# A change to a kernel

A Trainium2 kernel in raw Bass. Each change is traced through the code before it is run; then its result is given, and at the end why.

## The inputs

From the reference program:

~~~python
D_MODEL = 1024
BATCH = 1
SEQ = 512
DEPTH = 1
HEAD_DIM = 64
N_HEADS = D_MODEL // HEAD_DIM
MIX_WIDTH = N_HEADS * HEAD_DIM
N_HEADS_MOBA = N_HEADS // 4
N_HEADS_SB = N_HEADS // 4
N_HEADS_DIL = N_HEADS - N_HEADS_MOBA - N_HEADS_SB
MOBA_BLOCK = 256
MOBA_TOPK = 3
MOBA_QCHUNK = 32
SB_QBLOCK = 128
DIL_CONFIGS = ((128, 1), (512, 4), (2048, 16))
N_GROUPS = 4
EXPERTS_PER_GROUP = 4
MOE_TOPK = 2
D_EXPERT = D_MODEL // 4
NORM_EPS = 1e-6
NEG_INF = -1e30
kernel_name = "hymba_moba_stickbreak_dilated_hmoe"
_drawn_inputs = setup_inputs
def setup_inputs(seed: int = 0) -> dict:
    key = jax.random.key(seed)
    ks = jax.random.split(key, 16)
    f32 = jnp.float32
    D = D_MODEL
    def nrm(k, shape, scale):
        return jax.random.normal(k, shape, f32) * scale
    return {
        "x": nrm(ks[0], (BATCH, SEQ, D), 1.0),
        "ln1_g": 1.0 + nrm(ks[1], (DEPTH, D), 0.02),
        "w_in": nrm(ks[2], (DEPTH, D, 3 * MIX_WIDTH), D ** -0.5),
        "mix_norm_g": 1.0 + nrm(ks[3], (DEPTH, MIX_WIDTH), 0.02),
        "w_out": nrm(ks[4], (DEPTH, MIX_WIDTH, D), MIX_WIDTH ** -0.5),
        "ln2_g": 1.0 + nrm(ks[5], (DEPTH, D), 0.02),
        "w_group_router": nrm(ks[6], (DEPTH, D, N_GROUPS), D ** -0.5),
        "b_group_router": nrm(ks[7], (DEPTH, N_GROUPS), 0.01),
        "w_expert_router": nrm(ks[8], (DEPTH, N_GROUPS, D, EXPERTS_PER_GROUP), D ** -0.5),
        "b_expert_router": nrm(ks[9], (DEPTH, N_GROUPS, EXPERTS_PER_GROUP), 0.01),
        "w_gate": nrm(ks[10], (DEPTH, N_GROUPS, EXPERTS_PER_GROUP, D, D_EXPERT), D ** -0.5),
        "w_up": nrm(ks[11], (DEPTH, N_GROUPS, EXPERTS_PER_GROUP, D, D_EXPERT), D ** -0.5),
        "w_down": nrm(ks[12], (DEPTH, N_GROUPS, EXPERTS_PER_GROUP, D_EXPERT, D), D_EXPERT ** -0.5),
        "final_norm_g": 1.0 + nrm(ks[13], (D,), 0.02),
    }
def setup_inputs(seed=0):
    import zlib
    import numpy as np
    out = dict(_drawn_inputs(seed))
    spreads = {}
    factors = {'mix_norm_g': 3.708,
     'ln2_g': 3.196,
     'b_group_router': 8.0,
     'b_expert_router': 7.798,
     'final_norm_g': 2.746}
    for name, (base, spread) in spreads.items():
        noise = np.random.default_rng([zlib.crc32(name.encode()), seed]).standard_normal(out[name].shape)
        drawn = base * np.exp(spread * noise) if base else spread * noise
        out[name] = __import__('jax').numpy.asarray(drawn.astype(out[name].dtype))
    for name, factor in factors.items():
        out[name] = (out[name] * factor).astype(out[name].dtype)
    return out
~~~

## The kernel

This version passes the check below. Parts that the changes do not touch are left out, as marked.

~~~python
import concourse.bass as bass
from concourse import mybir
from contextlib import ExitStack
P = 128
SEQ, D = 512, 1024
HEADS, HD = 16, 64
TILES = SEQ // P
KC = D // P
PAIRS = HEADS // 2
SOFT_PAIRS = 6
GROUPS, PER_GROUP = 4, 4
EXPERTS = GROUPS * PER_GROUP
DE = D // 4
RC = DE // P
ROUTES = GROUPS + EXPERTS
TOPK = 2
SLOT_TURNS = SEQ // P
EPS = 1e-6
NEG = -1e30
UNITS = 2 * TILES
SETS = 4
EXPERT_TURNS = EXPERTS // SETS
WORDS = KC * 2 * DE + RC * D
COLS = SLOT_TURNS * EXPERTS
BIG = 1 << 20
SLOPES = [2.0 ** (-8.0 * (i + 1) / 4) for i in range(4)] + [2.0 ** (-8.0 * (i + 1) / 8) for i in range(8)]
MIX_GROUPS = [(0, 2), (2, 6), (6, 8)]
class Tally:
    def __init__(self, eng, sem):
        self.eng, self.sem, self.n, self.offset = eng, sem, 0, None
    def now(self):
        return self.n if self.offset is None else self.offset + self.n
    def mark(self, ins):
        ins.then_inc(self.sem, 1)
        self.n += 1
        return self.now()
    def wait(self, value=None):
        self.eng.wait_ge(self.sem, self.now() if value is None else value)
    def step(self, ins):
        self.mark(ins)
        self.wait()
    def enter(self, turn, per):
        self.first, self.per, self.offset = self.n, per, turn * per
    def leave(self, turns):
        assert self.n - self.first == self.per, (self.n - self.first, self.per)
        self.n, self.offset = self.first + turns * self.per, None
def decoder_layer(nc, x, gain1, w_qkv, gain_mix, w_out, gain2, w_route, b_route, w_expert, gain_final, out):
    F32, I32 = mybir.dt.float32, mybir.dt.int32
    U32 = mybir.dt.uint32
    ALU, ACT = mybir.AluOpType, mybir.ActivationFunctionType
    ctx = ExitStack()
    with ctx:
        def sb(name, shape, dt=F32):
            return ctx.enter_context(nc.sbuf_tensor(name, shape, dt))
        def sem(name):
            return ctx.enter_context(nc.semaphore(name))
        x_rows = sb("x_rows", [P, TILES, D])
# ... lines 58 to 60 left out
        wo = mixer_w[:, :].rearrange("p (c n) -> p c n", c=PAIRS)
        attn = sb("attn", [P, WORDS])
        o_all = sb("o_all", [P, PAIRS, SEQ])
        wide = sb("wide", [P, 2 * TILES * SEQ])
        at = [0]
        def part(region, words):
            at[0] += words
            return region[:, at[0] - words:at[0]]
        prob = part(attn, 4 * SEQ).rearrange("p (r n) -> p r n", r=4)
        qT, kT = part(attn, SEQ), part(attn, SEQ)
        v_tok = part(attn, SEQ).rearrange("p (j d) -> p j d", j=TILES)
        bias = part(attn, 2 * SEQ).rearrange("p (a n) -> p a n", a=2)
        log_count = part(attn, 2 * SEQ).rearrange("p (a n) -> p a n", a=2)
        neg_dist = part(attn, SEQ)
        assert at[0] <= WORDS
        probT = wide[:, :].rearrange("p (a j q) -> p a j q", a=2, j=TILES)
        SB_W = [SEQ - P * j for j in range(TILES)]
        SB_AT = [sum(SB_W[:j]) for j in range(TILES)]
        sb_n = sum(SB_W)
        vT = sb("vT", [P, SEQ])
        soft = [wide[:, a * sb_n:(a + 1) * sb_n] for a in range(2)]
        stick = [wide[:, 2 * sb_n:3 * sb_n], attn[:, 0:sb_n]]
        h_rows = o_all[:, :, :].rearrange("p c t -> p (c t)").rearrange("p (t d) -> p t d", t=TILES)
        h2_rows = wide[:, :].rearrange("p (t d) -> p t d", t=TILES)
        ident, ones = sb("ident", [P, P]), sb("ones", [P, P])
        neg_tri, neg_ones, before = sb("neg_tri", [P, P]), sb("neg_ones", [P, P]), sb("before", [P, P])
        slope = sb("slope", [P, 2 * SOFT_PAIRS])
        dist_i = wide[:, 0:SEQ].bitcast(I32)
        mod_i = wide[:, SEQ:2 * SEQ].bitcast(I32)
        hits, count = wide[:, 2 * SEQ:3 * SEQ], wide[:, 3 * SEQ:4 * SEQ]
        gain_m = sb("gain_m", [P, PAIRS])
        wr = sb("wr", [P, KC, ROUTES])
        br = sb("br", [1, ROUTES])
        ss = sb("ss", [P, TILES])
        var, rs, nt = sb("var", [P, TILES]), sb("rs", [P, TILES]), sb("nt", [P, TILES])
# ... lines 96 to 122 left out
        with ExitStack() as projecting:
            def split(name, shape):
                return [projecting.enter_context(nc.sbuf_tensor(f"{name}_{part}", shape, mybir.dt.float32r))
                        for part in ("high", "low")]
            hT = split("hT", [P, KC, SEQ])
            w_even, w_odd = split("w_even", [P, KC, P]), split("w_odd", [P, KC, P])
            w_raw = projecting.enter_context(nc.sbuf_tensor("w_raw", [P, 2, KC, P], F32))
# ... lines 130 to 147 left out
        bank = [ctx.enter_context(nc.psum_tensor(f"bank{i}", [P, 512], F32)) for i in range(8)]
        S, T, O_BANK, PQ, PK, PV = bank[0:2], bank[2:4], bank[4], bank[5], bank[6], bank[7]
        h2_dram = nc.dram_tensor("h2_dram", [SEQ, D], F32).ap()
        y_dram = nc.dram_tensor("y_dram", [SEQ * TOPK, D], F32).ap()
        x_in, gain_in, small_in = [sem(f"x_in{t}") for t in range(TILES)], sem("gain_in"), sem("small_in")
# ... lines 153 to 155 left out
        wo_in, hT_high = sem("wo_in"), sem("hT_high")
# ... lines 157 to 161 left out
        q_done, k_done, v_done = sem("q_done"), sem("k_done"), sem("v_done")
        qk_ready, vT_ready, v_turned, v_ready = sem("qk_ready"), sem("vT_ready"), sem("v_turned"), sem("v_ready")
        score_done, biased, exp_done, normed = sem("score_done"), sem("biased"), sem("exp_done"), sem("normed")
        prob_turned, probT_ready, pv_done, o_ready = sem("prob_turned"), sem("probT_ready"), sem("pv_done"), sem("o_ready")
        z_done, abs_done, ln_done, soft_ready = sem("z_done"), sem("abs_done"), sem("ln_done"), sem("soft_ready")
        stick_sum, stick_exp, stick_ready = sem("stick_sum"), sem("stick_exp"), sem("stick_ready")
        sq_ready, sq_summed, root_ready, y_ready = sem("sq_ready"), sem("sq_summed"), sem("root_ready"), sem("y_ready")
        root_in = sem("root_in")
        mixed, x1_ready, h2_ready, h2_stored = sem("mixed"), sem("x1_ready"), sem("h2_ready"), sem("h2_stored")
        turned2, h2T_ready, routed, logits_ready = sem("turned2"), sem("h2T_ready"), sem("routed"), sem("logits_ready")
# ... lines 172 to 182 left out
        def _(sp):
            for t in range(TILES):
                sp.dma_start(x_rows[:, t, :], x[t * P:(t + 1) * P, :]).then_inc(x_in[t], 16)
            sp.dma_start(gain_row[:, :], gain1.partition_broadcast(P)).then_inc(gain_in, 16)
            def load_w(n, w):
                sp.dma_start(w_whole[w], w_qkv[n, :, w * KC * P:(w + 1) * KC * P]
                             .rearrange("p (c m) -> p c m", c=KC)).then_inc(w_in[w], 16)
# ... lines 190 to 192 left out
            load_w(0, 2)
            sp.dma_start(gain_m[:, :], gain_mix).then_inc(small_in, 16)
            sp.dma_start(wr[:, :, :], w_route.rearrange("p (c n) -> p c n", c=KC)).then_inc(small_in, 16)
            sp.dma_start(br[:, :], b_route).then_inc(small_in, 16)
            sp.dma_start(wo, w_out.rearrange("p (c n) -> p c n", c=PAIRS)).then_inc(wo_in, 16)
            sp.dma_start(sets[0], w_expert[0]).then_inc(expert_in[0], 16)
            sp.wait_ge(rows_ready, TILES)
            sp.dma_start(gain_row[:, :], gain2.partition_broadcast(P)).then_inc(gain_in, 16)
            with sp.Fori(1, PAIRS) as n:
# ... lines 202 to 206 left out
                load_w(n, 2)
            sp.wait_ge(v_done, PAIRS)
            sp.dma_start(sets[1], w_expert[1]).then_inc(expert_in[1], 16)
            sp.wait_ge(mixed, TILES * 2)
            sp.dma_start(sets[2], w_expert[2]).then_inc(expert_in[2], 16)
            sp.dma_start(sets[3], w_expert[3]).then_inc(expert_in[3], 16)
            for t in range(TILES):
# ... lines 214 to 278 left out
            def gather(it, b):
                own.step(pool.tensor_copy(gather_at[:, b:b + 1], slot_of[:, bass.ds(it * SETS + b, 1)]))
                if not isinstance(it, int):
                    pool.tensor_tensor(pool_tick[:, b:b + 1], ones[0:1, 0:1], ones[0:1, 0:1], ALU.add)
                pool.indirect_dma_start(out=x_slot[:, b, :], out_offset=None, in_=h2_dram,
                                        in_offset=bass.IndirectOffsetOnAxis(ap=gather_at[:, b:b + 1].bitcast(U32), axis=0),
                                        bounds_check=last_token, oob_is_err=False).then_inc(gathered[b], 16)
            def scatter(it, b):
                pool.wait_ge(y0_copied, it * SETS + b + 1)
                pool.wait_ge(y1_copied, it * SETS + b + 1)
                own.step(pool.tensor_copy(scatter_at[:, b:b + 1], slot_to[:, bass.ds(it * SETS + b, 1)]))
                pool.tensor_tensor(pool_tick[:, SETS + b:SETS + b + 1], ones[0:1, 0:1], ones[0:1, 0:1], ALU.add)
                pool.indirect_dma_start(out=y_dram, out_offset=bass.IndirectOffsetOnAxis(ap=scatter_at[:, b:b + 1].bitcast(U32), axis=0),
                                        in_=y_slot[:, b, :], in_offset=None,
                                        bounds_check=last_row, oob_is_err=False).then_inc(scattered[b], 16)
# ... lines 294 to 302 left out
        def _(pe):
# ... lines 304 to 311 left out
            def project(n, w, dst, done):
                pe.wait_ge(w_low[w], n + 1)
                terms = ((0, 0), (1, 0), (0, 1))
                for c in range(KC):
                    for k, (of_w, of_h) in enumerate(terms):
                        mm = pe.matmul(dst[:, :], w_split[w][of_w][:, c, :], hT[of_h][:, c, :],
                                       start=(c + k == 0), stop=(c == KC - 1 and k == 2))
                mm.then_inc(done, 1)
            def turn_v(n):
                pe.wait_ge(vT_ready, n + 1)
                for j in range(TILES):
                    mm = pe.transpose(PV[:, j * P:(j + 1) * P], vT[:, j * P:(j + 1) * P], ident[:, :])
                mm.then_inc(v_turned, 1)
# ... lines 325 to 327 left out
            def scores(n, u):
                a, i = divmod(u, TILES)
                w = (i + 1) * P
                if u >= 2:
                    pe.wait_ge(biased, n * UNITS + (u - 1))
                h = slice(a * HD, (a + 1) * HD)
                pe.matmul(S[u % 2][:, 0:w], qT[h, i * P:w], kT[h, 0:w], start=True, stop=True).then_inc(score_done, 1)
            def turn(n, u):
                a, i = divmod(u, TILES)
                pe.wait_ge(normed, n * UNITS + (u + 1))
                if u >= 2:
                    pe.wait_ge(probT_ready, n * UNITS + (u - 1))
                for j in range(i + 1):
                    mm = pe.transpose(T[u % 2][:, j * P:(j + 1) * P], prob[:, u % 4, j * P:(j + 1) * P], ident[:, :])
                mm.then_inc(prob_turned, 1)
            def values(n, a, src, ready):
                ready()
                pe.wait_ge(v_ready, n + 1)
                if a == 0:
                    pe.wait_ge(o_ready, n + 1)
                for j in range(TILES):
                    mm = pe.matmul(O_BANK[a * HD:(a + 1) * HD, j * P:SEQ], v_tok[:, j, a * HD:(a + 1) * HD], src(j),
                                   start=(j == 0), stop=(j == TILES - 1), skip_group_check=True)
                mm.then_inc(pv_done, 1)
            with pe.Fori(0, SOFT_PAIRS) as n:
                pe.wait_ge(qk_ready, 2 * n + 2)
                for u in range(UNITS):
                    scores(n, u)
# ... lines 356 to 361 left out
                    if u == 6:
                        values(n, 0, lambda j: probT[:, 0, j, j * P:SEQ],
                               lambda: pe.wait_ge(probT_ready, n * UNITS + TILES))
                project(n + 1, 0, PQ, q_done)
                turn(n, UNITS - 2)
                project(n + 1, 1, PK, k_done)
                turn(n, UNITS - 1)
                values(n, 1, lambda j: probT[:, 1, j, j * P:SEQ],
                       lambda: pe.wait_ge(probT_ready, n * UNITS + UNITS))
            Z = bank[0:4]
            def stick_z(n, a):
                g = 2 * (n - SOFT_PAIRS) + a
                h = slice(a * HD, (a + 1) * HD)
                for j in reversed(range(TILES)):
                    if g >= 1:
                        pe.wait_ge(stick_exp, (g - 1) * TILES + TILES - j)
                    pe.matmul(Z[j][:, 0:SB_W[j]], kT[h, j * P:(j + 1) * P], qT[h, j * P:SEQ], start=True, stop=False,
                              skip_group_check=True).then_inc(z_done, 1)
            def stick_tail(n, a):
                g = 2 * (n - SOFT_PAIRS) + a
                for j in reversed(range(TILES)):
                    pe.wait_ge(soft_ready, g * TILES + TILES - j)
                    for jj in reversed(range(j, TILES)):
                        mm = pe.matmul(Z[j][:, (jj - j) * P:SB_W[j]], (neg_tri if jj == j else neg_ones)[:, :],
                                       soft[a][:, SB_AT[jj]:SB_AT[jj] + SB_W[jj]], start=False, stop=(jj == j),
                                       skip_group_check=True)
                    mm.then_inc(stick_sum, 1)
            for n in range(SOFT_PAIRS, PAIRS):
                g = 2 * (n - SOFT_PAIRS)
                pe.wait_ge(qk_ready, 2 * n + 2)
                stick_z(n, 0)
                project(n, 2, PV, v_done)
                stick_tail(n, 0)
                turn_v(n)
                stick_z(n, 1)
                if n + 1 < PAIRS:
                    project(n + 1, 0, PQ, q_done)
                    project(n + 1, 1, PK, k_done)
                for a in range(2):
                    if a == 1:
                        stick_tail(n, 1)
                    values(n, a, lambda j, a=a: stick[a][:, SB_AT[j]:SB_AT[j] + SB_W[j]],
                           lambda a=a, g=g: pe.wait_ge(stick_ready, (g + a + 1) * TILES))
            for g, (lo, hi) in enumerate(MIX_GROUPS):
                for n in range(lo, hi):
                    pe.wait_ge(sq_ready, n + 1)
                    mm = pe.matmul(bank[g][:, :], ones[:, :], probT[:, n // TILES, n % TILES, :], start=(n == lo), stop=(n == hi - 1))
                mm.then_inc(sq_summed, 1)
            def turn_h2(t):
                pe.wait_ge(h2_ready, t + 1)
                for c in range(KC):
                    if c % 4 == 0 and t:
                        pe.wait_ge(h2T_ready, 2 * t - 1 + c // 4)
                    mm = pe.transpose(S[c // 4][:, (c % 4) * P:(c % 4 + 1) * P], h2_rows[:, t, c * P:(c + 1) * P], ident[:, :])
                    if c % 4 == 3:
                        mm.then_inc(turned2, 1)
            def route(t):
                o = bank[2][:, t * ROUTES:(t + 1) * ROUTES]
                pe.matmul(o, ones[0:1, :], br[:, :], start=True, stop=False)
                for c in range(KC):
                    if c % 4 == 0:
                        pe.wait_ge(h2T_ready, 2 * t + 1 + c // 4)
                    mm = pe.matmul(o, h2T[:, t % 2, c, :], wr[:, c, :], start=False, stop=(c == KC - 1))
                mm.then_inc(routed, 1)
            pe.wait_ge(wo_in, 16)
            pe.wait_ge(small_in, 48)
            pe.wait_ge(y_ready, PAIRS)
            for t in range(TILES):
                for half in range(2):
                    m = 2 * t + half
                    if m >= 2:
                        pe.wait_ge(x1_ready, m - 1)
                    for n in range(PAIRS):
                        mm = pe.matmul(bank[4 + m % 2][:, :], o_all[:, n, t * P:(t + 1) * P], wo[:, n, half * 512:(half + 1) * 512],
                                       start=(n == 0), stop=(n == PAIRS - 1))
                    mm.then_inc(mixed, 1)
                    if t and half == 0:
                        turn_h2(t - 1)
                if t:
                    route(t - 1)
            turn_h2(TILES - 1)
            route(TILES - 1)
            pe.wait_ge(member_ready, 1)
# ... lines 445 to 458 left out
            XT, GU, AT, Y = bank[0:2], bank[2:4], bank[4], bank[5:7]
            def turn_rows(it, b):
                pe.wait_ge(gathered[b], it * 16 + 16)
                for c in range(KC):
                    if c % 4 == 0 and not (isinstance(it, int) and it + b == 0):
                        pe.wait_ge(xT_ready, it * (2 * SETS) + 2 * b - 1 + c // 4)
                    mm = pe.transpose(XT[c // 4][:, (c % 4) * P:(c % 4 + 1) * P], x_slot[:, b, c * P:(c + 1) * P], ident[:, :])
                mm.then_inc(xT_done, 1)
            def gate_up(it, b, half):
                w = sets[b][:, 0:KC * 2 * DE].rearrange("p (c f) -> p c f", c=KC)
                if half == 0:
                    pe.wait_ge(expert_in[b], it * 16 + 16)
                    if not (isinstance(it, int) and b < 2):
                        pe.wait_ge(act_ready, it * SETS + b - 1)
                pe.wait_ge(xT_ready, it * (2 * SETS) + 2 * b + half + 1)
                for c in range(half * 4, half * 4 + 4):
                    mm = pe.matmul(GU[b % 2][:, :], xT[:, b % 2, c, :], w[:, c, :], start=(c == 0), stop=(c == KC - 1))
                if half:
                    mm.then_inc(gu_done, 1)
            def turn_act(it, b):
                pe.wait_ge(act_ready, it * SETS + b + 1)
                for c in range(RC):
                    mm = pe.transpose(AT[:, c * P:(c + 1) * P], act_t[:, 3, c * P:(c + 1) * P], ident[:, :])
                mm.then_inc(actT_done, 1)
            def down(it, b):
                w = sets[b][:, KC * 2 * DE:].rearrange("p (c d) -> p c d", c=RC)
                pe.wait_ge(actT_ready, it * SETS + b + 1)
                for half in range(2):
                    if not (isinstance(it, int) and it * SETS + b == 0):
                        pe.wait_ge((y0_copied, y1_copied)[half], it * SETS + b)
                    for c in range(RC):
                        mm = pe.matmul(Y[half][:, :], actT[:, b % 2, c, :], w[:, c, half * 512:(half + 1) * 512],
                                       start=(c == 0), stop=(c == RC - 1))
                    mm.then_inc(y_done, 1)
            def expert_step(it, b, first=False):
                before = (it, b - 1) if b else (it - 1, SETS - 1)
                gate_up(it, b, 0)
                if not first:
                    turn_act(*before)
                gate_up(it, b, 1)
                turn_rows(*((it, b + 1) if b + 1 < SETS else (it + 1, 0)))
                if not first:
                    down(*before)
# ... lines 502 to 513 left out
        def _(act):
            own = Tally(act, act_own)
            act.preload_act_table_set("natural_log_exp_and_others")
            def root(v, r, wait, done):
                wait()
                own.step(act.activation(r, v, ACT.Ln))
                act.activation(r, r, ACT.Exp, scale=-0.5).then_inc(done, 1)
            for t in range(TILES):
                act.wait_ge(x_in[t], 16)
                act.activation(h_rows[:, t, :], x_rows[:, t, :], ACT.Square, accum_out=ss[:, t:t + 1]).then_inc(squares_done, 1)
            root(var[:, :], rs[:, :], lambda: act.wait_ge(root_in, 1), root_ready)
            def split_high(n, w):
                act.wait_ge(w_in[w], n * 16 + 16)
                if w == 2:
                    act.wait_ge(q_done, n + 1)
                elif not isinstance(n, int) or n:
                    act.wait_ge((v_done, k_done)[w], n)
                act.activation(w_split[w][0][:, :, :], w_whole[w], ACT.Copy).then_inc(w_high[w], 1)
            split_high(0, 0)
            split_high(0, 1)
            for c in range(KC):
                act.wait_ge(turned, c + 1)
                act.activation(hT[0][:, c, :], S[c % 2][:, :], ACT.Copy).then_inc(hT_high, 1)
            act.wait_ge(count_ready, 1)
            act.activation(log_count[:, 1, :], count, ACT.Ln).then_inc(count_ready, 1)
            def evac_q(n):
                act.wait_ge(q_done, n + 1)
                act.activation(qT, PQ[:, :], ACT.Copy, scale=HD ** -0.5).then_inc(qk_ready, 1)
            def evac_k(n):
                act.wait_ge(k_done, n + 1)
                act.activation(kT, PK[:, :], ACT.Copy).then_inc(qk_ready, 1)
            evac_q(0)
            split_high(0, 2)
            evac_k(0)
            def exponent(n, u):
                a, i = divmod(u, TILES)
                w = (i + 1) * P
                act.wait_ge(biased, n * UNITS + (u + 1))
                act.activation(prob[:, u % 4, 0:w], prob[:, u % 4, 0:w], ACT.Exp, bias=neg_max[:, u:u + 1], scale=-1.0,
                               accum_out=den[:, u:u + 1]).then_inc(exp_done, 1)
            def store_T(n, u):
                a, i = divmod(u, TILES)
                act.wait_ge(prob_turned, n * UNITS + (u + 1))
                act.activation(probT[:, a, 0:i + 1, i * P:(i + 1) * P],
                               T[u % 2][:, 0:(i + 1) * P].rearrange("p (j q) -> p j q", q=P), ACT.Copy).then_inc(probT_ready, 1)
            with act.Fori(0, SOFT_PAIRS) as n:
                for u in range(UNITS):
                    exponent(n, u)
                    if u >= 2:
                        store_T(n, u - 2)
                    if u in (4, 5):
                        split_high(n + 1, u - 4)
                evac_q(n + 1)
                split_high(n + 1, 2)
                store_T(n, UNITS - 2)
                evac_k(n + 1)
                store_T(n, UNITS - 1)
            for n in range(SOFT_PAIRS, PAIRS):
                for a in range(2):
                    g = 2 * (n - SOFT_PAIRS) + a
                    for j in reversed(range(TILES)):
                        cols = stick[a][:, SB_AT[j]:SB_AT[j] + SB_W[j]]
                        act.wait_ge(z_done, g * TILES + TILES - j)
                        if g >= 2:
                            act.wait_ge(pv_done, 2 * SOFT_PAIRS + g - 1)
                        own.step(act.activation(cols, bank[j][:, 0:SB_W[j]], ACT.Abs))
                        own.step(act.activation(cols, cols, ACT.Exp, scale=-1.0))
                        act.activation(cols, cols, ACT.Ln, bias=1.0).then_inc(ln_done, 1)
                    for j in reversed(range(TILES)):
                        cols = stick[a][:, SB_AT[j]:SB_AT[j] + SB_W[j]]
                        act.wait_ge(stick_sum, g * TILES + TILES - j)
                        act.activation(cols, bank[j][:, 0:SB_W[j]], ACT.Exp).then_inc(stick_exp, 1)
                    if a == 0 and n + 1 < PAIRS:
                        split_high(n + 1, 0)
                        split_high(n + 1, 1)
                    if a == 1 and n + 1 < PAIRS:
                        evac_q(n + 1)
                        split_high(n + 1, 2)
                        evac_k(n + 1)
            for n in range(PAIRS):
                act.wait_ge(o_ready, n + 2)
                if n == 0:
                    act.wait_ge(pv_done, 2 * PAIRS)
                act.activation(probT[:, n // TILES, n % TILES, :], o_all[:, n, :], ACT.Square).then_inc(sq_ready, 1)
            for g in range(3):
                root((kT, qT, bias[:, 0, :])[g], prob[:, g, :],
                     lambda g=g: act.wait_ge(root_in, 2 + g), root_ready)
            def evac_h2T(t):
                for half in range(2):
                    act.wait_ge(turned2, 2 * t + half + 1)
                    act.activation(h2T[:, t % 2, 4 * half:4 * half + 4, :],
                                   bank[half][:, :].rearrange("p (c s) -> p c s", c=4), ACT.Copy).then_inc(h2T_ready, 1)
            for t in range(TILES):
                act.wait_ge(x1_ready, 2 * t + 2)
                act.activation(h2_rows[:, t, :], x_rows[:, t, :], ACT.Square, accum_out=ss[:, t:t + 1]).then_inc(squares_done, 1)
                root(var[:, t:t + 1], rs[:, t:t + 1], lambda: act.wait_ge(root_in, 5 + t), root_ready)
                if t:
                    evac_h2T(t - 1)
# ... lines 612 to 621 left out
            def evac_xT(it, b):
                act.wait_ge(xT_done, it * SETS + b + 1)
                for half in range(2):
                    act.activation(xT[:, b % 2, 4 * half:4 * half + 4, :],
                                   bank[half][:, :].rearrange("p (c s) -> p c s", c=4), ACT.Copy).then_inc(xT_ready, 1)
            def silu_exp(it, b):
                act.wait_ge(gu_done, it * SETS + b + 1)
                if not (isinstance(it, int) and it * SETS + b == 0):
                    act.wait_ge(act_ready, it * SETS + b)
                act.activation(act_t[:, 0, :], bank[2 + b % 2][:, 0:DE], ACT.Exp, scale=-1.0).then_inc(sig_ready, 1)
            def evac_actT(it, b):
                act.wait_ge(actT_done, it * SETS + b + 1)
                act.activation(actT[:, b % 2, :, :], bank[4][:, 0:DE].rearrange("p (c s) -> p c s", c=RC),
                               ACT.Copy).then_inc(actT_ready, 1)
            def evac_y0(it, b):
                act.wait_ge(y_done, it * (2 * SETS) + 2 * b + 1)
                if not isinstance(it, int):
                    act.wait_ge(scattered[b], it * 16)
                act.activation(y_slot[:, b, 0:512], bank[5][:, :], ACT.Copy).then_inc(y0_copied, 1)
            def expert_step(it, b, first=False):
                before = (it, b - 1) if b else (it - 1, SETS - 1)
                if not first:
                    evac_actT(*before)
                silu_exp(it, b)
                evac_xT(*((it, b + 1) if b + 1 < SETS else (it + 1, 0)))
                if not first:
                    evac_y0(*before)
# ... lines 649 to 662 left out
        def _(dve):
            own = Tally(dve, dve_own)
            roots = [0]
            def variance(v, total, n):
                dve.tensor_scalar(v, total, 1.0 / n, EPS, ALU.mult, ALU.add).then_inc(root_in, 1)
            def refine(v, r, tmp):
                roots[0] += 1
                dve.wait_ge(root_ready, roots[0])
                own.step(dve.tensor_tensor(tmp, r, r, ALU.mult))
                own.step(dve.tensor_tensor(tmp, tmp, v, ALU.mult))
                own.step(dve.tensor_scalar(tmp, tmp, -0.5, 1.5, ALU.mult, ALU.add))
                own.step(dve.tensor_tensor(r, r, tmp, ALU.mult))
# ... lines 675 to 682 left out
            def split_low(n, w):
                high, low = w_split[w]
                dve.wait_ge(w_high[w], n + 1)
                dve.tensor_tensor(low[:, :, :], w_whole[w], high[:, :, :].bitcast(F32), ALU.subtract).then_inc(w_low[w], 1)
# ... lines 687 to 703 left out
            def evac_vT(n):
                dve.wait_ge(v_done, n + 1)
                dve.tensor_copy(vT[:, :], PV[:, :]).then_inc(vT_ready, 1)
            def evac_v(n):
                dve.wait_ge(v_turned, n + 1)
                dve.tensor_copy(v_tok[:, :, :], PV[:, :].rearrange("p (j d) -> p j d", j=TILES)).then_inc(v_ready, 1)
            def bias_scores(n, u):
                a, i = divmod(u, TILES)
                w = (i + 1) * P
                dve.wait_ge(score_done, n * UNITS + (u + 1))
                dve.memset(dve_tick[:, u:u + 1], 0.0)
                dve.tensor_tensor_reduce(out=prob[:, u % 4, 0:w], in0=S[u % 2][:, 0:w], in1=bias[:, a, SEQ - w:SEQ],
                                         scale=-1.0, scalar=3e38, op0=ALU.add, op1=ALU.min,
                                         accum_out=neg_max[:, u:u + 1]).then_inc(biased, 1)
            def normalise(n, u):
                a, i = divmod(u, TILES)
                w = (i + 1) * P
                dve.wait_ge(exp_done, n * UNITS + (u + 1))
                own.step(dve.reciprocal(rden[:, u:u + 1], den[:, u:u + 1]))
                dve.tensor_scalar(prob[:, u % 4, 0:w], prob[:, u % 4, 0:w], rden[:, u:u + 1], None, ALU.mult).then_inc(normed, 1)
            def evac_o(n):
                dve.wait_ge(pv_done, 2 * n + 2)
                if isinstance(n, int):
                    dst = o_all[:, n, :]
                else:
                    dst = o_all[:, bass.ds(n, 1), :].rearrange("p a t -> p (a t)")
                dve.tensor_copy(dst, O_BANK[:, :]).then_inc(o_ready, 1)
            with dve.Fori(0, SOFT_PAIRS) as n:
                own.enter(n, 2 + UNITS)
# ... lines 733 to 749 left out
                split_low(n + 1, 2)
                evac_o(n)
            own.leave(SOFT_PAIRS)
            for n in range(SOFT_PAIRS, PAIRS):
                for a in range(2):
                    g = 2 * (n - SOFT_PAIRS) + a
                    for j in reversed(range(TILES)):
# ... lines 757 to 760 left out
                        diag = soft[a][:, SB_AT[j]:SB_AT[j] + P]
                        dve.tensor_tensor(diag, diag, before[:, :], ALU.mult).then_inc(soft_ready, 1)
                    if a == 0:
                        evac_vT(n)
                        evac_v(n)
                        if n + 1 < PAIRS:
                            split_low(n + 1, 0)
                            split_low(n + 1, 1)
                if n + 1 < PAIRS:
                    split_low(n + 1, 2)
                evac_o(n)
            dve.wait_ge(small_in, 48)
            for g, (lo, hi) in enumerate(MIX_GROUPS):
                v = (kT, qT, bias[:, 0, :])[g]
                dve.wait_ge(sq_summed, g + 1)
                variance(v, bank[g][:, :], (hi - lo) * P)
                dve.wait_ge(root_in, 2 + g)
                refine(v, prob[:, g, :], bias[:, 1, :])
                for n in range(lo, hi):
                    dve.scalar_tensor_tensor(out=o_all[:, n, :], in0=o_all[:, n, :], scalar=gain_m[:, n:n + 1],
                                             in1=prob[:, g, :], op0=ALU.mult, op1=ALU.mult).then_inc(y_ready, 1)
            for t in range(TILES):
                for half in range(2):
                    cols = x_rows[:, t, half * 512:(half + 1) * 512]
                    dve.wait_ge(mixed, 2 * t + half + 1)
                    dve.tensor_tensor(cols, bank[4 + half][:, :], cols, ALU.add).then_inc(x1_ready, 1)
                dve.wait_ge(squares_done, TILES + t + 1)
                variance(var[:, t:t + 1], ss[:, t:t + 1], D)
                dve.wait_ge(root_in, 5 + t)
                refine(var[:, t:t + 1], rs[:, t:t + 1], nt[:, t:t + 1])
                dve.wait_ge(gain_in, 32)
                dve.scalar_tensor_tensor(out=h2_rows[:, t, :], in0=x_rows[:, t, :], scalar=rs[:, t:t + 1], in1=gain_row[:, :],
                                         op0=ALU.mult, op1=ALU.mult).then_inc(h2_ready, 1)
            def best(lo):
                for t in range(lo, lo + TILES):
                    own.mark(dve.max(out=top[:, t, :], in_=pad[:, t, :]))
                own.wait()
                for t in range(lo, lo + TILES):
                    own.mark(dve.max_index(out=top_i[:, t, :], in_max=top[:, t, :], in_values=pad[:, t, :]))
                own.wait()
                own.step(dve.tensor_copy(idx_f[:, lo:lo + TILES, :], top_i[:, lo:lo + TILES, 0:2]))
# ... lines 802 to 806 left out
            best(0)
            dve.tensor_scalar(gsm[:, 0, :], top[:, 0:TILES, 0], -1.0, None, ALU.mult).then_inc(gate_in, 1)
            own.step(dve.tensor_tensor(pick[:, :, :], iota[:, 0:GROUPS].unsqueeze(1).to_broadcast([P, TILES, GROUPS]),
                                       idx_f[:, 0:TILES, 0:1].to_broadcast([P, TILES, GROUPS]), ALU.is_equal))
# ... lines 811 to 869 left out
            def swiglu(it, b):
                gu = bank[2 + b % 2]
                dve.wait_ge(sig_ready, it * SETS + b + 1)
                own.step(dve.tensor_scalar(act_t[:, 1, :], act_t[:, 0, :], 1.0, None, ALU.add))
                own.step(dve.reciprocal(act_t[:, 1, :], act_t[:, 1, :]))
                own.step(dve.tensor_tensor(act_t[:, 2, :], gu[:, 0:DE], act_t[:, 1, :], ALU.mult))
                dve.tensor_tensor(act_t[:, 3, :], gu[:, DE:2 * DE], act_t[:, 2, :], ALU.mult).then_inc(act_ready, 1)
            def evac_y1(it, b):
                dve.wait_ge(y_done, it * (2 * SETS) + 2 * b + 2)
                if not isinstance(it, int):
                    dve.wait_ge(scattered[b], it * 16)
                dve.tensor_copy(y_slot[:, b, 512:1024], bank[6][:, :]).then_inc(y1_copied, 1)
            def expert_step(it, b, first=False):
                swiglu(it, b)
                if not first:
                    evac_y1(*((it, b - 1) if b else (it - 1, SETS - 1)))
# ... lines 886 to 910 left out
def kernel(x, ln1_g, w_in, mix_norm_g, w_out, ln2_g, w_group_router, b_group_router, w_expert_router,
# ... lines 912 to 936 left out
    args = [nc.dram_tensor(n, a.shape, mybir.dt.float32, kind="ExternalInput").ap() for n, a in arrays.items()]
    out = nc.dram_tensor("out", (SEQ, D), mybir.dt.float32, kind="ExternalOutput").ap()
# ... lines 939 to 942 left out
~~~

## The check

Each version is built for the chip and then run in the instruction-level simulator with its race detector on. The run must end, and the outputs must be finite and agree with the reference within bounds. A version can fail by a data race, a semaphore race, a deadlock, NaN or inf, wrong values, a read of memory that it has not written, or a refusal by the build. The simulator fills memory that was never written with NaN and refuses most reads of bytes that still belong to an earlier tile.

## Change 1, to the kernel above

~~~diff
--- before.py
+++ after.py
@@ -25,6 +25,9 @@
 BIG = 1 << 20
 SLOPES = [2.0 ** (-8.0 * (i + 1) / 4) for i in range(4)] + [2.0 ** (-8.0 * (i + 1) / 8) for i in range(8)]
 MIX_GROUPS = [(0, 2), (2, 6), (6, 8)]
+MIX_STEPS = [(g, t, half) for g in range(3) for t in range(TILES) for half in range(2)]
+MIX_BANKS = [5 + m % 2 if m < 4 * TILES else 3 + m % 4 for m in range(6 * TILES)]
+FILLS = [0, 3, 8, 11, 4 * TILES]
 class Tally:
     def __init__(self, eng, sem):
         self.eng, self.sem, self.n, self.offset = eng, sem, 0, None
@@ -78,6 +81,7 @@
         SB_AT = [sum(SB_W[:j]) for j in range(TILES)]
         sb_n = sum(SB_W)
         vT = sb("vT", [P, SEQ])
+        squares = [bias[:, 0, :], bias[:, 1, :], log_count[:, 0, :], log_count[:, 1, :], neg_dist, attn[:, sb_n:sb_n + SEQ]]
         soft = [wide[:, a * sb_n:(a + 1) * sb_n] for a in range(2)]
         stick = [wide[:, 2 * sb_n:3 * sb_n], attn[:, 0:sb_n]]
         h_rows = o_all[:, :, :].rearrange("p c t -> p (c t)").rearrange("p (t d) -> p t d", t=TILES)
@@ -89,6 +93,7 @@
         mod_i = wide[:, SEQ:2 * SEQ].bitcast(I32)
         hits, count = wide[:, 2 * SEQ:3 * SEQ], wide[:, 3 * SEQ:4 * SEQ]
         gain_m = sb("gain_m", [P, PAIRS])
+        mix_var, mix_root, mix_tmp = (sb(n, [P, 3 * TILES]) for n in ("mix_var", "mix_root", "mix_tmp"))
         wr = sb("wr", [P, KC, ROUTES])
         br = sb("br", [1, ROUTES])
         ss = sb("ss", [P, TILES])
@@ -165,7 +170,7 @@
         prob_turned, probT_ready, pv_done, o_ready = sem("prob_turned"), sem("probT_ready"), sem("pv_done"), sem("o_ready")
         z_done, abs_done, ln_done, soft_ready = sem("z_done"), sem("abs_done"), sem("ln_done"), sem("soft_ready")
         stick_sum, stick_exp, stick_ready = sem("stick_sum"), sem("stick_exp"), sem("stick_ready")
-        sq_ready, sq_summed, root_ready, y_ready = sem("sq_ready"), sem("sq_summed"), sem("root_ready"), sem("y_ready")
+        sq_ready, sq_summed, root_ready, wo_scaled = sem("sq_ready"), sem("sq_summed"), sem("root_ready"), sem("wo_scaled")
         root_in = sem("root_in")
         mixed, x1_ready, h2_ready, h2_stored = sem("mixed"), sem("x1_ready"), sem("h2_ready"), sem("h2_stored")
         turned2, h2T_ready, routed, logits_ready = sem("turned2"), sem("h2T_ready"), sem("routed"), sem("logits_ready")
@@ -207,7 +212,7 @@
                 load_w(n, 2)
             sp.wait_ge(v_done, PAIRS)
             sp.dma_start(sets[1], w_expert[1]).then_inc(expert_in[1], 16)
-            sp.wait_ge(mixed, TILES * 2)
+            sp.wait_ge(mixed, len(MIX_STEPS))
             sp.dma_start(sets[2], w_expert[2]).then_inc(expert_in[2], 16)
             sp.dma_start(sets[3], w_expert[3]).then_inc(expert_in[3], 16)
             for t in range(TILES):
@@ -386,27 +391,64 @@
                                        soft[a][:, SB_AT[jj]:SB_AT[jj] + SB_W[jj]], start=False, stop=(jj == j),
                                        skip_group_check=True)
                     mm.then_inc(stick_sum, 1)
-            for n in range(SOFT_PAIRS, PAIRS):
-                g = 2 * (n - SOFT_PAIRS)
-                pe.wait_ge(qk_ready, 2 * n + 2)
-                stick_z(n, 0)
-                project(n, 2, PV, v_done)
-                stick_tail(n, 0)
-                turn_v(n)
-                stick_z(n, 1)
-                if n + 1 < PAIRS:
-                    project(n + 1, 0, PQ, q_done)
-                    project(n + 1, 1, PK, k_done)
-                for a in range(2):
-                    if a == 1:
-                        stick_tail(n, 1)
-                    values(n, a, lambda j, a=a: stick[a][:, SB_AT[j]:SB_AT[j] + SB_W[j]],
-                           lambda a=a, g=g: pe.wait_ge(stick_ready, (g + a + 1) * TILES))
-            for g, (lo, hi) in enumerate(MIX_GROUPS):
+            def sum_squares(lo, hi):
                 for n in range(lo, hi):
+                    g = [n < high for _, high in MIX_GROUPS].index(True)
                     pe.wait_ge(sq_ready, n + 1)
-                    mm = pe.matmul(bank[g][:, :], ones[:, :], probT[:, n // TILES, n % TILES, :], start=(n == lo), stop=(n == hi - 1))
-                mm.then_inc(sq_summed, 1)
+                    for t in range(TILES):
+                        mm = pe.matmul(PV[:, g * TILES + t:g * TILES + t + 1], squares[n % len(squares)][:, t * P:(t + 1) * P], ones[:, 0:1],
+                                       start=(n == lo and t == 0), stop=(n + 1 == hi), skip_group_check=True)
+                    mm.then_inc(sq_summed, 1)
+            def mix(first, end):
+                for m in range(first, end):
+                    g, t, half = MIX_STEPS[m]
+                    bank_users = [i for i in range(m) if MIX_BANKS[i] == MIX_BANKS[m]]
+                    if bank_users:
+                        pe.wait_ge(x1_ready, bank_users[-1] + 1)
+                    elif MIX_BANKS[m] == 4:
+                        pe.wait_ge(o_ready, PAIRS + 1)
+                    lo, hi = MIX_GROUPS[g]
+                    if t + half == 0:
+                        pe.wait_ge(wo_scaled, hi)
+                        pe.wait_ge(o_ready, hi + 1)
+                    for n in range(lo, hi):
+                        mm = pe.matmul(bank[MIX_BANKS[m]][:, :], o_all[:, n, t * P:(t + 1) * P], wo[:, n, half * 512:(half + 1) * 512],
+                                       start=(n == lo), stop=(n == hi - 1))
+                    mm.then_inc(mixed, 1)
+            def stick_values(n, a):
+                values(n, a, lambda j: stick[a][:, SB_AT[j]:SB_AT[j] + SB_W[j]],
+                       lambda: pe.wait_ge(stick_ready, (2 * (n - SOFT_PAIRS) + a + 1) * TILES))
+            n = SOFT_PAIRS
+            pe.wait_ge(qk_ready, 2 * n + 2)
+            stick_z(n, 0)
+            project(n, 2, PV, v_done)
+            stick_tail(n, 0)
+            turn_v(n)
+            stick_z(n, 1)
+            project(n + 1, 0, PQ, q_done)
+            pe.wait_ge(v_ready, n + 1)
+            sum_squares(0, SOFT_PAIRS)
+            project(n + 1, 1, PK, k_done)
+            stick_values(n, 0)
+            stick_tail(n, 1)
+            stick_values(n, 1)
+            n += 1
+            pe.wait_ge(qk_ready, 2 * n + 2)
+            stick_z(n, 0)
+            pe.wait_ge(root_in, 3)
+            project(n, 2, PV, v_done)
+            mix(FILLS[0], FILLS[1])
+            stick_tail(n, 0)
+            turn_v(n)
+            stick_z(n, 1)
+            mix(FILLS[1], FILLS[2])
+            stick_values(n, 0)
+            stick_tail(n, 1)
+            mix(FILLS[2], FILLS[3])
+            stick_values(n, 1)
+            mix(FILLS[3], FILLS[4])
+            pe.wait_ge(v_ready, PAIRS)
+            sum_squares(SOFT_PAIRS, PAIRS)
             def turn_h2(t):
                 pe.wait_ge(h2_ready, t + 1)
                 for c in range(KC):
@@ -423,21 +465,12 @@
                         pe.wait_ge(h2T_ready, 2 * t + 1 + c // 4)
                     mm = pe.matmul(o, h2T[:, t % 2, c, :], wr[:, c, :], start=False, stop=(c == KC - 1))
                 mm.then_inc(routed, 1)
-            pe.wait_ge(wo_in, 16)
             pe.wait_ge(small_in, 48)
-            pe.wait_ge(y_ready, PAIRS)
-            for t in range(TILES):
-                for half in range(2):
-                    m = 2 * t + half
-                    if m >= 2:
-                        pe.wait_ge(x1_ready, m - 1)
-                    for n in range(PAIRS):
-                        mm = pe.matmul(bank[4 + m % 2][:, :], o_all[:, n, t * P:(t + 1) * P], wo[:, n, half * 512:(half + 1) * 512],
-                                       start=(n == 0), stop=(n == PAIRS - 1))
-                    mm.then_inc(mixed, 1)
-                    if t and half == 0:
-                        turn_h2(t - 1)
+            first = FILLS[-1]
+            for t in range(TILES):
+                mix(first + 2 * t, first + 2 * t + 2)
                 if t:
+                    turn_h2(t - 1)
                     route(t - 1)
             turn_h2(TILES - 1)
             route(TILES - 1)
@@ -545,6 +578,12 @@
             evac_q(0)
             split_high(0, 2)
             evac_k(0)
+            def scale_wo(n):
+                if isinstance(n, int):
+                    rows = wo[:, n, :]
+                else:
+                    rows = wo[:, bass.ds(n, 1), :].rearrange("p a d -> p (a d)")
+                act.activation(rows, rows, ACT.Copy, scale=gain_m[:, bass.ds(n, 1)]).then_inc(wo_scaled, 1)
             def exponent(n, u):
                 a, i = divmod(u, TILES)
                 w = (i + 1) * P
@@ -563,11 +602,20 @@
                         store_T(n, u - 2)
                     if u in (4, 5):
                         split_high(n + 1, u - 4)
+                    if u == 6:
+                        act.wait_ge(wo_in, 16)
+                        act.wait_ge(small_in, 48)
+                        scale_wo(n)
                 evac_q(n + 1)
                 split_high(n + 1, 2)
                 store_T(n, UNITS - 2)
                 evac_k(n + 1)
                 store_T(n, UNITS - 1)
+            def square(n):
+                act.wait_ge(o_ready, n + 2)
+                if n >= len(squares):
+                    act.wait_ge(sq_summed, n + 1 - len(squares))
+                act.activation(squares[n % len(squares)], o_all[:, n, :], ACT.Square).then_inc(sq_ready, 1)
             for n in range(SOFT_PAIRS, PAIRS):
                 for a in range(2):
                     g = 2 * (n - SOFT_PAIRS) + a
@@ -583,28 +631,29 @@
                         cols = stick[a][:, SB_AT[j]:SB_AT[j] + SB_W[j]]
                         act.wait_ge(stick_sum, g * TILES + TILES - j)
                         act.activation(cols, bank[j][:, 0:SB_W[j]], ACT.Exp).then_inc(stick_exp, 1)
-                    if a == 0 and n + 1 < PAIRS:
+                    if a == 0 and n == SOFT_PAIRS:
                         split_high(n + 1, 0)
                         split_high(n + 1, 1)
-                    if a == 1 and n + 1 < PAIRS:
+                        for k in range(SOFT_PAIRS):
+                            square(k)
+                        scale_wo(SOFT_PAIRS)
+                        scale_wo(SOFT_PAIRS + 1)
+                    if a == 0 and n > SOFT_PAIRS:
+                        square(SOFT_PAIRS)
+                    if a == 1 and n == SOFT_PAIRS:
                         evac_q(n + 1)
                         split_high(n + 1, 2)
                         evac_k(n + 1)
-            for n in range(PAIRS):
-                act.wait_ge(o_ready, n + 2)
-                if n == 0:
-                    act.wait_ge(pv_done, 2 * PAIRS)
-                act.activation(probT[:, n // TILES, n % TILES, :], o_all[:, n, :], ACT.Square).then_inc(sq_ready, 1)
-            for g in range(3):
-                root((kT, qT, bias[:, 0, :])[g], prob[:, g, :],
-                     lambda g=g: act.wait_ge(root_in, 2 + g), root_ready)
+                        root(mix_var[:, 0:2 * TILES], mix_root[:, 0:2 * TILES], lambda: act.wait_ge(root_in, 3), root_ready)
+            square(PAIRS - 1)
+            root(mix_var[:, 2 * TILES:], mix_root[:, 2 * TILES:], lambda: act.wait_ge(root_in, 4), root_ready)
             def evac_h2T(t):
                 for half in range(2):
                     act.wait_ge(turned2, 2 * t + half + 1)
                     act.activation(h2T[:, t % 2, 4 * half:4 * half + 4, :],
                                    bank[half][:, :].rearrange("p (c s) -> p c s", c=4), ACT.Copy).then_inc(h2T_ready, 1)
             for t in range(TILES):
-                act.wait_ge(x1_ready, 2 * t + 2)
+                act.wait_ge(x1_ready, FILLS[-1] + 2 * t + 2)
                 act.activation(h2_rows[:, t, :], x_rows[:, t, :], ACT.Square, accum_out=ss[:, t:t + 1]).then_inc(squares_done, 1)
                 root(var[:, t:t + 1], rs[:, t:t + 1], lambda: act.wait_ge(root_in, 5 + t), root_ready)
                 if t:
@@ -750,6 +799,15 @@
                 split_low(n + 1, 2)
                 evac_o(n)
             own.leave(SOFT_PAIRS)
+            def add_mixed(first, end):
+                for m in range(first, end):
+                    g, t, half = MIX_STEPS[m]
+                    cols = x_rows[:, t, half * 512:(half + 1) * 512]
+                    dve.wait_ge(mixed, m + 1)
+                    if m >= 2 * TILES:
+                        dve.wait_ge(x1_ready, m + 1 - 2 * TILES)
+                    dve.scalar_tensor_tensor(out=cols, in0=bank[MIX_BANKS[m]][:, :], scalar=mix_root[:, g * TILES + t:g * TILES + t + 1],
+                                             in1=cols, op0=ALU.mult, op1=ALU.add).then_inc(x1_ready, 1)
             for n in range(SOFT_PAIRS, PAIRS):
                 for a in range(2):
                     g = 2 * (n - SOFT_PAIRS) + a
@@ -762,28 +820,32 @@
                         dve.tensor_tensor(diag, diag, before[:, :], ALU.mult).then_inc(soft_ready, 1)
                     if a == 0:
                         evac_vT(n)
-                        evac_v(n)
                         if n + 1 < PAIRS:
+                            evac_v(n)
                             split_low(n + 1, 0)
                             split_low(n + 1, 1)
-                if n + 1 < PAIRS:
+                        else:
+                            add_mixed(FILLS[0], FILLS[1])
+                            evac_v(n)
+                if n == SOFT_PAIRS:
                     split_low(n + 1, 2)
-                evac_o(n)
-            dve.wait_ge(small_in, 48)
-            for g, (lo, hi) in enumerate(MIX_GROUPS):
-                v = (kT, qT, bias[:, 0, :])[g]
-                dve.wait_ge(sq_summed, g + 1)
-                variance(v, bank[g][:, :], (hi - lo) * P)
-                dve.wait_ge(root_in, 2 + g)
-                refine(v, prob[:, g, :], bias[:, 1, :])
-                for n in range(lo, hi):
-                    dve.scalar_tensor_tensor(out=o_all[:, n, :], in0=o_all[:, n, :], scalar=gain_m[:, n:n + 1],
-                                             in1=prob[:, g, :], op0=ALU.mult, op1=ALU.mult).then_inc(y_ready, 1)
-            for t in range(TILES):
-                for half in range(2):
-                    cols = x_rows[:, t, half * 512:(half + 1) * 512]
-                    dve.wait_ge(mixed, 2 * t + half + 1)
-                    dve.tensor_tensor(cols, bank[4 + half][:, :], cols, ALU.add).then_inc(x1_ready, 1)
+                    dve.wait_ge(sq_summed, SOFT_PAIRS)
+                    for g, (lo, hi) in enumerate(MIX_GROUPS[0:2]):
+                        cols = slice(g * TILES, (g + 1) * TILES)
+                        variance(mix_var[:, cols], PV[:, cols], (hi - lo) * P)
+                    dve.wait_ge(root_in, 3)
+                    refine(mix_var[:, 0:2 * TILES], mix_root[:, 0:2 * TILES], mix_tmp[:, 0:2 * TILES])
+                    evac_o(n)
+            add_mixed(FILLS[1], FILLS[3])
+            evac_o(PAIRS - 1)
+            add_mixed(FILLS[3], FILLS[4])
+            dve.wait_ge(sq_summed, PAIRS)
+            cols = slice(2 * TILES, 3 * TILES)
+            variance(mix_var[:, cols], PV[:, cols], (PAIRS - SOFT_PAIRS) * P)
+            dve.wait_ge(root_in, 4)
+            refine(mix_var[:, cols], mix_root[:, cols], mix_tmp[:, cols])
+            for t in range(TILES):
+                add_mixed(FILLS[-1] + 2 * t, FILLS[-1] + 2 * t + 2)
                 dve.wait_ge(squares_done, TILES + t + 1)
                 variance(var[:, t:t + 1], ss[:, t:t + 1], D)
                 dve.wait_ge(root_in, 5 + t)
~~~

### Trace

1. Hunks in order.
 - Constants: `MIX_STEPS` (24 triples), `MIX_BANKS` (5,6 alternating for m<16, then 3,4,5,6,3,4,5,6), `FILLS` = 0,3,8,11,16.
 - `squares`: six 512-word views of `attn`. `mix_var/mix_root/mix_tmp`: 12 words per partition each (144 bytes in all). `y_ready` becomes `wo_scaled`.
 - SP: `mixed` threshold goes from 8 to 24.
 - PE: new `sum_squares` (bank 7), `mix` (banks 3 to 6), the stick loop unrolled, old square sums and mixing removed with waits on `wo_in`, `y_ready`.
 - ACT: `scale_wo`, `square`, moved roots, new `x1_ready` threshold.
 - DVE: `add_mixed`, moved variance/refine/`evac_v`/`evac_o`, old in-place scaling of `o_all` removed with its `small_in` wait.

2. Algebra. The old code scaled `o_all[:, n, :]` by gain and root, then multiplied by `wo`. Now `gain_m[:, n]` scales row block n of `wo`, whose partition is the same feature. The root depends on token, and a mix output has tokens on partitions, so `scalar=mix_root[:, g * TILES + t:...]` per partition is the same factor. `sum_squares` uses a [feature, token] chunk as stationary and `ones[:, 0:1]` as moving, giving [token, 1] at column g*4+t. Divisors are 256, 512, 256, matching groups (0,2),(2,6),(6,8). The result agrees.

3. Do the squares views overlap live data? `attn` offsets: prob 0:2048, qT 2048, kT 2560, v_tok 3072, bias 3584:4608, log_count 4608:5632, neg_dist 5632:6144. `sb_n` = 512+384+256+128 = 1280, so `squares[5]` is 1280:1792, in prob rows 2 and 3; `stick[1]` is 0:1280. All are disjoint from qT, kT, v_tok and `stick[1]`.

4. Earlier users of those bytes. `square(0)` waits only `o_ready` 2; is bias still read by pair 5? ACT comes to it after waiting `stick_sum` 4, which needs `soft_ready` from DVE work issued behind the whole soft loop, and the Trainium skill says VectorE is strict FIFO. So DVE reads of bias, log_count and neg_dist are over. The bias-building lines are left out; the printed ones put them no later than `split_low(n + 1, 2)` if on DVE. Prob rows 2 and 3 are read by PE `turn(5, 6)` and `turn(5, 7)`, ahead of `values(5, 1)`, `evac_o(5)` and `o_ready` 7, which `square(5)` waits for.

5. Bank 7 and its written bits. `sum_squares(0, 6)` comes after `pe.wait_ge(v_ready, n + 1)` = 7, so DVE has emptied v. The one start is n=0, t=0. By the Trainium skill's PSUM page it clears bits of the whole bank across the written quadrants; t=1..3 then overwrite, n=1 adds, n=2 opens columns 4..7 with clear bits and overwrites, n=3..5 add. No second start erases a sum. The second call, n=6,7, starts afresh on columns 8..11, when columns 0..7 have been consumed. Group 0 never gets `stop`; that page states `last_mm` has no effect, and `skip_group_check=True` is given.

6. Does `project(7, 2, PV)` overwrite sums still being read? It sits behind `pe.wait_ge(root_in, 3)`. Increments: first variance 1, group 0 gives 2, group 1 gives 3, both after reading PV. Closed. Later values 4 and 5+t match the ACT waits, and `refine` counts roots 2, 3, 4+t in the order ACT produces them.

7. Deadlock in pair 6. PE: `stick_tail(6,0)`, `turn_v`, `stick_z(6,1)`, project q (needs DVE `split_low(7,0)`), `sum_squares` (needs six ACT squares, after `split_high(7,1)` whose `k_done` 7 is old), project k, values, tail, values. DVE does soft g=1, then `split_low(7,2)`, which needs ACT past its a=1 exponents, which need `stick_tail(6,1)`; that PE tail needs soft g=1 only. Then `sq_summed` 6 is already reached; ACT root waits `root_in` 3, DVE refine waits `root_ready` 2, then `evac_o(6)`. No cycle.

8. Pair 7, first fill. PE after project v runs m=0,1,2; m=2 reuses bank 5 and waits `x1_ready` 1. DVE: soft g=2 (fed by `stick_z(7,0)`), `evac_vT`, `add_mixed(0,3)`, then `evac_v`. m=0 to bank 5 is free since `qk_ready` 16 means q and k were evacuated. `mix` m=0 also waits `wo_scaled` 2 and `o_ready` 3. Then `stick_tail(7,0)`, `turn_v`, and `evac_v` follows. Progress holds.

9. Middle fill. PE `stick_z(7,1)` precedes `mix(3,8)`; m=5 waits `x1_ready` 4, i.e. `add_mixed(3)`, which DVE issues after soft g=3. Soft g=3 needs ACT's ln for g=3: ACT first does `square(6)` (`o_ready` 8 reached, `sq_summed` 1 reached) and then reads the Z banks already written. So DVE comes through. m=7 needs 6. `stick_values(7,0)` needs `v_ready` 8, issued before soft g=3. `mix(8,11)`: m=8 waits `wo_scaled` 6 and `x1_ready` 7; m=10 waits 9. `add_mixed(8)` waits `x1_ready` 1 for the same `x_rows` columns, and m=15 waits 8. Good.

10. Last fills. `evac_o(7)` follows `add_mixed` up to 10, needing `mixed` 11, issued before `stick_values(7,1)`. PE m=13 waits `x1_ready` 12, DVE m=11 after `evac_o(7)`. `sum_squares(6,8)` needs `square(7)`, which needs `o_ready` 9 and `sq_summed` 2. Then m=16 goes to bank 3: no explicit bank wait, but PE has waited `stick_ready` 16, which lies behind the last exponent reads of bank 3, assuming the left-out `stick_ready` producer consumes those exponents. m=17 on bank 4 has `o_ready` 9. m=18 waits 15, m=20 waits 17, m=23 waits 20. ACT waits 16+2t+2, matching two adds per t. `turn_h2` uses banks 0 and 1, `route` bank 2, clear of 3 to 6.

11. Removed waits. `wo_in` and `small_in` moved to ACT before `scale_wo(0)`; PE reaches `wo` through `wo_scaled` 2, 6, 8. ACT increments 0..5 in the loop, then two more. Sets 2 and 3 load after 24 mixes, when PE has finished `wo` and all squares. `h2_rows` on `wide` is written after the last stick values. Other users of `mixed` or `x1_ready` in left-out lines cannot be checked.

12. Legality. `scale_wo` uses a `[128,1]` scale with Copy; the Trainium skill's ScalarE page allows a per-partition pointer scale. The register offset on scale resembles other dynamic slices in the code; its builder acceptance is not shown. `scalar_tensor_tensor` has one PSUM input, within the limit.

13. Forecast. Nothing found breaks order, values or progress. The riskiest new access is `project(7, 2, PV)` and the later sums on bank 7, closed by `pe.wait_ge(root_in, 3)` and `pe.wait_ge(v_ready, PAIRS)`. Remaining doubt lies in left-out lines and the dynamic scale operand. A pass is expected.

Verdict before the run: it passes the check (chance of passing: 82 in 100).

### Result

The version passed the check.

## Why change 1 passed

A near version deadlocked:

~~~text
DeadlockException: Deadlock detected!
simulate(): machine quiescent with 60 timeline(s) still parked — deadlock:
  core 0 I-1705: parked on SemWait { wait: SyncWait { sync_type: semaphore, id: 154, ant_name: Some("stick_sum"), wait_mode: sem_ge_imm, wait_value: Some(5), wait_reg: None }, receive_overhead_ns: 8 }
  core 0 I-2293: parked on SemWait { wait: SyncWait { sync_type: semaphore, id: 111, ant_name: Some("wv_high"), wait_mode: sem_ge_imm, wait_value: Some(8), wait_reg: None }, receive_overhead_ns: 7 }
[cut]
~~~

From that version to this one:

~~~diff
--- before.py
+++ after.py
@@ -82,5 +82,5 @@
         sb_n = sum(SB_W)
         vT = sb("vT", [P, SEQ])
-        squares = [bias[:, 0, :], bias[:, 1, :], log_count[:, 0, :], log_count[:, 1, :]]
+        squares = [bias[:, 0, :], bias[:, 1, :], log_count[:, 0, :], log_count[:, 1, :], neg_dist, attn[:, sb_n:sb_n + SEQ]]
         soft = [wide[:, a * sb_n:(a + 1) * sb_n] for a in range(2)]
         stick = [wide[:, 2 * sb_n:3 * sb_n], attn[:, 0:sb_n]]
@@ -397,6 +397,6 @@
                     pe.wait_ge(sq_ready, n + 1)
                     for t in range(TILES):
-                        mm = pe.matmul(PV[:, g * TILES + t:g * TILES + t + 1], squares[n % 4][:, t * P:(t + 1) * P], ones[:, 0:1],
-                                       start=(n == MIX_GROUPS[g][0]), stop=(n + 1 == MIX_GROUPS[g][1]), skip_group_check=True)
+                        mm = pe.matmul(PV[:, g * TILES + t:g * TILES + t + 1], squares[n % len(squares)][:, t * P:(t + 1) * P], ones[:, 0:1],
+                                       start=(n == lo and t == 0), stop=(n + 1 == hi), skip_group_check=True)
                     mm.then_inc(sq_summed, 1)
             def mix(first, end):
@@ -614,7 +614,7 @@
             def square(n):
                 act.wait_ge(o_ready, n + 2)
-                if n >= 4:
-                    act.wait_ge(sq_summed, n - 3)
-                act.activation(squares[n % 4], o_all[:, n, :], ACT.Square).then_inc(sq_ready, 1)
+                if n >= len(squares):
+                    act.wait_ge(sq_summed, n + 1 - len(squares))
+                act.activation(squares[n % len(squares)], o_all[:, n, :], ACT.Square).then_inc(sq_ready, 1)
             for n in range(SOFT_PAIRS, PAIRS):
                 for a in range(2):
@@ -635,5 +635,5 @@
                         split_high(n + 1, 0)
                         split_high(n + 1, 1)
-                        for k in range(4):
+                        for k in range(SOFT_PAIRS):
                             square(k)
                         scale_wo(SOFT_PAIRS)
@@ -645,6 +645,4 @@
                         split_high(n + 1, 2)
                         evac_k(n + 1)
-                        for k in range(4, SOFT_PAIRS):
-                            square(k)
                         root(mix_var[:, 0:2 * TILES], mix_root[:, 0:2 * TILES], lambda: act.wait_ge(root_in, 3), root_ready)
             square(PAIRS - 1)
~~~

The weak place is the order of PE and ACT in the first stick pair. PE issues `sum_squares(0, SOFT_PAIRS)` before `stick_tail(n, 1)`, and its `pe.wait_ge(sq_ready, n + 1)` climbs to 6. ACT's a=1 exponents wait for `stick_sum` values 5 to 8, which only that later `stick_tail` raises. All six squares must therefore be issued before ACT's first a=1 wait on `stick_sum`. `for k in range(SOFT_PAIRS):` inside `if a == 0 and n == SOFT_PAIRS:` does this, and six views in `squares` let them run with no `sq_summed` wait, since `n >= len(squares)` is false for 0 to 5.

The near version had four views, issued four squares there, and left `for k in range(4, SOFT_PAIRS):` behind the a=1 exponents and `evac_k(n + 1)`. PE stops at `sq_ready` 5 while ACT stops earlier in its stream at `stick_sum` 5 (g=1, j=3: 4 + 4 - 3). The message prints that wait at I-1705. I-2293, `wv_high` 8, fits DVE in `split_low(n + 1, 2)`, which waits for ACT's later `split_high(n + 1, 2)`. PE's own parked wait is in the cut part, so naming it is likely rather than printed.

The rule comes from the code: each engine's stream stops at an unmet wait, so an increment placed behind that wait never comes.

On a chip. No chip run of this version is shown, and a pass in the simulator leaves that open.

The trace in hindsight. Step 7 decided it: it follows `sum_squares` (six ACT squares), the a=1 exponents and `stick_tail(6,1)`, exactly the ring that closed in the near version. Steps 3 and 4 support it by showing the two extra views free. Step 13 names bank 7 as the riskiest access rather than this order, so the closing line it picks is not the one that the near run tests. Recounted and right: `stick_ready` 16, `x1_ready` 15, 17 and 20 for m=18, 20 and 23, and `sq_summed` 1 and 2. Steps 4, 10 and 11 lean on left-out producers or users. The pass settles, for this checker, the register-offset scale operand of step 12 and that no race was found on bank 3; it does not show which wait keeps that order, so step 10's assumption about the left-out `stick_ready` producer stays open.

To carry over. When a reduction is moved between dependent stages on one engine, check that every producer it waits for is issued on its own engine before any wait that the first engine's later work must satisfy, and that the buffer count allows it.
